# A change to a kernel

A Trainium2 kernel in raw Bass. Each change is traced through the code before it is run; then its result is given, and at the end why.

## The inputs

From the reference program:

~~~python
D_MODEL = 1024
BATCH = 1
SEQ = 256
DEPTH = 2
P_DIM = 256
NORM_EPS = 1e-6
MLA_HEADS = 8
MLA_Q_RANK = 384
MLA_KV_RANK = 256
MLA_NOPE = 64
MLA_ROPE = 32
MLA_V = 64
ROPE_THETA = 10000.0
Q_BLOCK = 128
DIL_CONFIGS = ((128, 1), (512, 4), (2048, 16))
DIL_GROUPS = len(DIL_CONFIGS)
DIL_HEADS_PER_GROUP = 8
DIL_HEADS = DIL_GROUPS * DIL_HEADS_PER_GROUP
DIL_HEAD_DIM = 64
DIL_WIDTH = DIL_HEADS * DIL_HEAD_DIM
D_FF = 3584
N_EXPERTS = 8
TOP_K = 2
D_EXPERT = 3584
N_DENSE_LAYERS = (DEPTH + 1) // 2
N_MOE_LAYERS = DEPTH // 2
IN_WIDTHS = (MLA_Q_RANK, MLA_KV_RANK, MLA_ROPE, DIL_WIDTH, DIL_WIDTH, DIL_WIDTH, D_MODEL, D_MODEL)
D_IN = sum(IN_WIDTHS)
kernel_name = "hybrid_mla_dilated_moe_ple"
_drawn_inputs = setup_inputs
def setup_inputs(seed: int = 0) -> dict:
    key = jax.random.key(seed)
    keys = jax.random.split(key, 32)
    counter = iter(range(32))
    nk = lambda: keys[next(counter)]
    w = lambda shape, fan_in: jax.random.normal(nk(), shape, jnp.float32) * (fan_in ** -0.5)
    gain = lambda shape: 1.0 + 0.05 * jax.random.normal(nk(), shape, jnp.float32)
    start = jax.random.randint(nk(), (BATCH, 1), 0, 1024, dtype=jnp.int32)
    positions = start + jnp.arange(SEQ, dtype=jnp.int32)[None, :]
    return {
        "x": jax.random.normal(nk(), (BATCH, SEQ, D_MODEL), jnp.float32),
        "p": jax.random.normal(nk(), (DEPTH, BATCH, SEQ, P_DIM), jnp.float32),
        "positions": positions,
        "attn_norm": gain((DEPTH, D_MODEL)),
        "w_in": w((DEPTH, D_MODEL, D_IN), D_MODEL),
        "q_norm": gain((DEPTH, MLA_Q_RANK)),
        "w_uq": w((DEPTH, MLA_Q_RANK, MLA_HEADS * (MLA_NOPE + MLA_ROPE)), MLA_Q_RANK),
        "kv_norm": gain((DEPTH, MLA_KV_RANK)),
        "w_ukv": w((DEPTH, MLA_KV_RANK, MLA_HEADS * (MLA_NOPE + MLA_V)), MLA_KV_RANK),
        "w_br_mla": w((DEPTH, MLA_HEADS * MLA_V, D_MODEL), MLA_HEADS * MLA_V),
        "w_br_dil": w((DEPTH, DIL_HEADS_PER_GROUP * DIL_HEAD_DIM, D_MODEL), DIL_HEADS_PER_GROUP * DIL_HEAD_DIM),
        "w_out": w((DEPTH, D_MODEL, D_MODEL), D_MODEL),
        "ffn_norm": gain((DEPTH, D_MODEL)),
        "dense_w_gate": w((N_DENSE_LAYERS, D_MODEL, D_FF), D_MODEL),
        "dense_w_up": w((N_DENSE_LAYERS, D_MODEL, D_FF), D_MODEL),
        "dense_w_down": w((N_DENSE_LAYERS, D_FF, D_MODEL), D_FF),
        "router_w": w((N_MOE_LAYERS, D_MODEL, N_EXPERTS), D_MODEL),
        "router_b": 0.01 * jax.random.normal(nk(), (N_MOE_LAYERS, N_EXPERTS), jnp.float32),
        "moe_w_gate": w((N_MOE_LAYERS, N_EXPERTS, D_MODEL, D_EXPERT), D_MODEL),
        "moe_w_up": w((N_MOE_LAYERS, N_EXPERTS, D_MODEL, D_EXPERT), D_MODEL),
        "moe_w_down": w((N_MOE_LAYERS, N_EXPERTS, D_EXPERT, D_MODEL), D_EXPERT),
        "ple_norm": gain((DEPTH, D_MODEL)),
        "ple_w_gate": w((DEPTH, D_MODEL, D_MODEL), D_MODEL),
        "ple_w_proj": w((DEPTH, P_DIM, D_MODEL), P_DIM),
        "final_norm": gain((D_MODEL,)),
    }
def setup_inputs(seed=0):
    import zlib
    import numpy as np
    out = dict(_drawn_inputs(seed))
    spreads = {}
    factors = {'q_norm': 4.904, 'kv_norm': 3.171, 'router_b': 22.25, 'ple_norm': 3.361}
    for name, (base, spread) in spreads.items():
        noise = np.random.default_rng([zlib.crc32(name.encode()), seed]).standard_normal(out[name].shape)
        drawn = base * np.exp(spread * noise) if base else spread * noise
        out[name] = __import__('jax').numpy.asarray(drawn.astype(out[name].dtype))
    for name, factor in factors.items():
        out[name] = (out[name] * factor).astype(out[name].dtype)
    return out
~~~

## The kernel

This version passes the check below. Parts that the changes do not touch are left out, as marked.

~~~python
from contextlib import ExitStack
import numpy as np
import concourse.bass as bass
from concourse import mybir
F32 = mybir.dt.float32
F32R = mybir.dt.float32r
I32 = mybir.dt.int32
U32 = mybir.dt.uint32
ALU = mybir.AluOpType
ACT = mybir.ActivationFunctionType
AX = mybir.AxisListType
P = 128
D = 1024
S = 256
T = S // P
KD = D // P
CH = 512
# ... lines 18 to 25 left out
NF = FF // CH
NE = 8
# ... lines 28 to 31 left out
UPF = 12
# ... lines 33 to 47 left out
MLA_BATCHES = [(0, 0, 4), (0, 4, 4), (1, 0, 2), (1, 2, 2), (1, 4, 2), (1, 6, 2)]
DIL_BATCHES = [(t, h) for h in range(DH) for t in range(T)]
NB_M = len(MLA_BATCHES)
# ... lines 51 to 64 left out
def trunk_kernel(nc, x, p, positions, attn_norm, q_norm, kv_norm, ffn_norm, router_w, router_b, ple_norm,
                 final_norm, stream, out):
    ctx = ExitStack()
    with ctx:
        ctx.enter_context(nc.allow_non_contiguous_dma(reason="small transposing loads of positions"))
        base = (nc.sbuf_base + 63) // 64 * 64
# ... lines 71 to 73 left out
        def at(name, shape, dtype, offset):
            return nc.alloc_sbuf_tensor_at(name, shape, dtype=dtype, offset=offset)
# ... lines 76 to 88 left out
        xs = sb("xs", [P, T, D])
# ... lines 90 to 95 left out
        ident = sb("ident", [P, P])
        iota = sb("iota", [P, P])
# ... lines 98 to 106 left out
        rx = sb("rx", [P, 9, T])
        rq8 = sb("rq", [P, 2, T])
# ... lines 109 to 119 left out
        Tr = region(20480)
# ... lines 121 to 137 left out
        hnat = at("hnat", [P, T, D], F32, Tr)
# ... lines 139 to 164 left out
        hs_hi = at("hs_hi", [P, KD, P], F32R, Dr + 16384)
        hs_lo = at("hs_lo", [P, KD, P], F32R, Dr + 20480)
        e_sig = at("e_sig", [P, CH], F32, Dr + 24576)
        e_act = at("e_act", [P, CH], F32, Dr + 26624)
        eaT_hi = at("eaT_hi", [P, 4, P], F32R, Dr + 28672)
# ... lines 170 to 175 stand in the diff
        rw = at("rw", [P, KD, NE], F32, rt0)
        rw_hl = at("rw_hl", [P, KD, 2, NE], F32R, rt0 + 256)
        rb = at("rb", [P, NE], F32, rt0 + 768)
        lg = at("lg", [P, T, NE], F32, rt0 + 800)
        mx8 = at("mx8", [P, T, 8], F32, rt0 + 864)
# ... lines 181 to 183 left out
        oh2 = at("oh2", [P, T, NE], F32, rt0 + 1120)
        mask = at("mask", [P, T, NE], F32, rt0 + 1184)
        gts = at("gts", [P, T, NE], F32, rt0 + 1248)
        slot = at("slot", [P, T, NE], F32, rt0 + 1312)
        dv = at("dv", [P, T], F32, rt0 + 1376)
# ... lines 189 to 196 stand in the diff
        psg = at("psg", [P, T, D], F32, Dr)
        pp = (o_mla, o_dil)
        ps = ctx.enter_context(nc.psum_tensor("ps", [P, 8, CH], F32))
        def sem(name):
            return ctx.enter_context(nc.semaphore(name))
        raw_in = [sem(f"raw_in{j}") for j in range(RAW)]
        hi_done = sem("hi_done")
        lo_done = sem("lo_done")
        used = sem("used")
        LO0, US0 = 2 * RAW, RING
        x_in, x1_in, pos_in, const_ok = sem("x_in"), sem("x1_in"), sem("pos_in"), sem("const_ok")
        gain0_in, gain1_in, raw0_in = sem("gain0_in"), sem("gain1_in"), sem("raw0_in")
        gain_in, glat_in, p_in, rw_in = sem("gain_in"), sem("glat_in"), sem("p_in"), sem("rw_in")
        v_link, g_link = sem("v_link"), sem("g_link")
        ang_ok, trig_ok, rot_ok = sem("ang_ok"), sem("trig_ok"), sem("rot_ok")
        n_sq, n_ms, n_rs, n_hn = sem("n_sq"), sem("n_ms"), sem("n_rs"), sem("n_hn")
        n_tr, n_hi, n_lo = sem("n_tr"), sem("n_hi"), sem("n_lo")
        class Norm:
            def __init__(self, k):
                self.sq = n_sq
                self.hn = n_hn
                self.ms, self.rs, self.k = n_ms, n_rs, k
# ... lines 219 to 257 left out
                                                          ("sig", "t1", "act", "tr", "hi", "lo", "xadd"))
        (r_w, r_log, r_v, r_sg, r_msk, r_rank, r_np, hn_h, hn_l) = (sem("r_" + n) for n in (
            "w", "log", "v", "sg", "msk", "rank", "np", "hnh", "hnl"))
        (e_sigd, e_t1, e_actd, e_tr, e_hi, e_lo, e_sel, e_gath, e_hsh, e_hsl, e_st, e_stev, e_yhi, e_ylo,
# ... lines 262 to 267 stand in the diff
        def pair_blocks(b0, rows=P):
            return ps[0:rows, b0:b0 + 2, :].rearrange("p t (k j) -> p t k j", j=P)
        def od_half(dst, g):
            return dst[:, 2 * g:2 * g + 2, :].rearrange("p k (t j) -> p t k j", t=T)
# ... lines 272 to 285 left out
        def lat_groups(dst):
            ds, banks = [], []
# ... lines 288 to 307 left out
        def _(sp):
            xv = x.rearrange("a (t p) d -> p (a t) d", p=P)
            sp.dma_start(xs[:, :, 0:CH], xv[:, :, 0:CH]).then_inc(x_in, 16)
# ... lines 311 to 314 left out
            sp.dma_start(xs[:, :, CH:D], xv[:, :, CH:D]).then_inc(x1_in, 16)
            sp.dma_start(gain[:, CH:D], attn_norm[0, CH:D].partition_broadcast(P)).then_inc(gain1_in, 16)
            def load(s, src, ds=0):
                sp.wait_ge(lo_done, 2 * s + 2 + ds)
# ... lines 319 to 346 left out
        def _(g):
# ... lines 348 to 356 left out
            def link(ins):
                gl[0] += 1
                ins.then_inc(g_link, 1)
                g.wait_ge(g_link, gl[0])
# ... lines 361 to 363 left out
            def power_attn(i):
                n = layers[i].n1
                link(power(n))
                g.tensor_tensor(rq8[:, i, :], rx[:, n.k, :], eighth[:], ALU.mult).then_inc(n.rs, 1)
            def power_lat(n):
                g.wait_ge(n.ms, n.k + 1)
                g.tensor_tensor(rstd[:], ms[:, 0:4], nhalf[:, 0:4], ALU.pow).then_inc(n.rs, 1)
# ... lines 371 to 377 left out
            g.sem_inc(const_ok, 1)
# ... lines 379 to 390 left out
            g.sem_inc(const_ok, 1)
# ... lines 392 to 397 left out
            def dist_masks():
                g.wait_ge(trig_ok, 1)
                for m in range(DG):
                    link(g.affine_select(out=dist[:, m, :], in_=dist[:, m, :], compare_op=ALU.is_ge, fill=BIG,
                                         base=P, pattern=[[-1, 256]], channel_multiplier=1))
                link(g.affine_select(out=dist[:, 0, :], in_=dist[:, 0, :], compare_op=ALU.is_ge, fill=BIG,
                                     base=0, pattern=[[1, 256]], channel_multiplier=-1))
            def rotate(dst, t, n):
                x1, x2 = dst[:, :, 0:16], dst[:, :, 16:32]
                c = cos[:, t, :].unsqueeze(1).to_broadcast([P, n, 16])
                s = sin[:, t, :].unsqueeze(1).to_broadcast([P, n, 16])
                g.tensor_tensor(rt[:, 0, 0:n, :], x1, c, ALU.mult)
                g.tensor_tensor(rt[:, 1, 0:n, :], x2, s, ALU.mult)
                g.tensor_tensor(rt[:, 2, 0:n, :], x2, c, ALU.mult)
# ... lines 412 to 417 stand in the diff
                    g.wait_ge(y.n1.hn, y.n1.g + 4)
                    load_gain(ffn_norm[i])
                    power_attn(i)
                power_lat(y.nl)
# ... lines 422 to 431 left out
                g.sem_inc(y.rope_q, 1)
                for t in range(T):
                    link(g.tensor_copy(knat[:, t, :, NOPE:HQK], krope[:, t, :].unsqueeze(1).to_broadcast([P, MH, ROPE])))
                g.sem_inc(y.rope_k, 1)
                g.wait_ge(y.nl.hn, y.nl.g + 4)
# ... lines 437 to 444 left out
                if i == 0:
                    link(power(y.n2))
                    g.tensor_tensor(r2[:], rx[:, y.n2.k, :], rx[:, y.n2.k, :], ALU.mult).then_inc(y.n2.rs, 1)
                else:
# ... lines 449 to 454 stand in the diff
            power(nfin).then_inc(nfin.rs, 1)
        @block.scalar
        def _(a):
            cur = [0]
            def split_to(n, dyn=0, de=0, kinds=None):
                while cur[0] < n:
                    u = cur[0]
                    s = u // 2
                    if u == 0:
                        a.wait_ge(raw0_in, 16)
                    else:
                        a.wait_ge(raw_in[s % RAW], 16 * (s // RAW + 1) + de)
                    a.wait_ge(used, dyn + u + 1)
                    src, dst = unit_views(u, raw, hi)
                    a.activation(dst, src, ACT.Copy).then_inc(hi_done, 1)
                    cur[0] += 1
            def square_lat(n):
                for j, (src, spare) in enumerate(lat_pairs()):
                    a.activation(spare, src, ACT.Square, accum_out=ss[:, j:j + 1]).then_inc(n.sq, 1)
            def square(n, h, sem=None, base=0):
                for j in (2 * h, 2 * h + 1):
                    t = groups[j][1]
                    if sem is None:
                        a.wait_ge(n.hn, n.g + j + 1)
                    else:
                        a.wait_ge(sem, base + j + 1)
                    a.activation(junk[:, j, :], xs[:, t, CH * h:CH * h + CH], ACT.Square,
                                 accum_out=ss[:, j:j + 1]).then_inc(n.sq, 1)
            def round_groups(trs, his, dsts, banks, base=0):
                for j, (dst, bank) in enumerate(zip(dsts, banks)):
                    a.wait_ge(trs, base + j + 1)
                    a.activation(dst, bank, ACT.Copy).then_inc(his, 1)
            def hT_round(n, h):
                dsts, banks = hT_groups(hT_hi)
                for j in (2 * h, 2 * h + 1):
                    a.wait_ge(n.tr, n.g + j + 1)
                    a.activation(dsts[j], banks[j], ACT.Copy).then_inc(n.hi, 1)
            def scale_ready(n):
                a.wait_ge(n.rs, n.k + 1)
            def col(n, t):
                return rx[:, n.k, t:t + 1]
            def done(u, dyn=0):
                a.wait_ge(used, dyn + u + 1 + US0)
            def attn(i, dyn=0, de=0):
# ... lines 499 to 510 left out
                for t in range(T):
                    a.activation(lat[:, t, CH:LAT + ROPE], ps[:, t, 0:160], ACT.Copy,
                                 scale=col(y.n1, t)).then_inc(y.ev_act, 1)
# ... lines 514 to 519 left out
                for j in range(3):
# ... lines 521 to 525 left out
                    for t in range(T):
                        a.activation(vd[:, t, CH * j:CH * j + CH], ps[:, 2 * (j % 2) + t, :], ACT.Copy,
                                     scale=col(y.n1, t)).then_inc(y.ev_act, 1)
# ... lines 529 to 549 left out
                def chunk_evac(j):
# ... lines 551 to 554 left out
                    for t in range(T):
                        a.activation(chunk[:, j % 2, t, :], ps[:, bank + t, :], ACT.Copy,
                                     scale=rq8[:, i, t:t + 1] if j < 3 else col(y.n1, t)).then_inc(y.ev_act, 1)
                def exps(n):
# ... lines 559 to 561 left out
                    nh, w = (MLA_BATCHES[n][2], 128 * (MLA_BATCHES[n][0] + 1)) if n < NB_M else (
# ... lines 563 to 582 left out
                def gate_evac(j, func, sig):
                    done(b + U_G + 4 * j + 3)
                    for t in range(T):
                        a.activation(gates[:, j // 2, t, CH * (j % 2):CH * (j % 2) + CH], ps[:, GATE_BANKS[t], :], func,
                                     scale=col(y.n1, t)).then_inc(sig, 1)
# ... lines 588 to 629 left out
                his, banks = hT_groups(hT_hi)
# ... lines 631 to 650 left out
            def ple_gate(i, c, dyn=0):
# ... lines 652 to 654 left out
                for t in range(T):
                    a.activation(psg[:, t, CH * c:CH * c + CH], ps[:, 4 + 2 * c + t, :], ACT.Sigmoid,
                                 scale=col(y.n3, t)).then_inc(y.pev_act, 1)
# ... lines 658 to 663 left out
            def f_sigmoid(u, dyn, n):
                a.wait_ge(used, dyn + u + 1 + US0)
                a.activation(f_sig[:, 0, :], ps[:, 0, :], ACT.Sigmoid, scale=col(layers[0].n2, 0))
                a.activation(f_sig[:, 1, :], ps[:, 1, :], ACT.Sigmoid, scale=col(layers[0].n2, 1)).then_inc(f_sigd, 1)
            def f_round(n):
                a.wait_ge(f_tr, n)
                a.activation(tok_blocks(faT_hi, 4), pair_blocks(6), ACT.Copy).then_inc(f_hi, 1)
# ... lines 671 to 675 left out
            with a.Fori(0, NF - 1) as j:
                ub = b + 8
                dj, dr = j * UPF, j * 16
# ... lines 679 to 709 left out
            n2 = layers[1].n2
            scale_ready(n2)
            for t in range(T):
                a.activation(hn_hi[:, t, :], hnat[:, t, :], ACT.Copy, scale=col(n2, t)).then_inc(hn_h, 1)
# ... lines 714 to 716 left out
            a.activation(w12[:, 1, :], dv[:], ACT.Sigmoid, scale=-1.0).then_inc(r_sg, 1)
            proj_out(1)
            a.wait_ge(r_np, 1)
            npv = a.value_load(npass[0:1, 0:1], min_val=1, max_val=2)
            b = FF0[1]
# ... lines 722 to 736 stand in the diff
                    split_to(ub + 7, dyn, dr)
                    a.wait_ge(e_actd, ch + 1)
                    done(ub + 3, dyn)
# ... lines 740 to 787 stand in the diff
            cur[0] = g0
            split_to(g0 + 3, **kw)
            hT_round(n3, 0)
# ... lines 791 to 800 left out
            for t in range(T):
                m = hnat[:, t, 0:CH]
                a.activation(m, m, ACT.Copy, scale=col(nfin, t)).then_inc(fin_act, 1)
        @block.vector
        def _(v):
            cur = [0]
            vl = [0]
            def link(ins):
                vl[0] += 1
                ins.then_inc(v_link, 1)
                v.wait_ge(v_link, vl[0])
            def split_to(n, dyn=0):
                while cur[0] < n:
                    u = cur[0]
                    v.wait_ge(hi_done, dyn + u + 1)
                    src, h = unit_views(u, raw, hi)
                    _, dst = unit_views(u, raw, lo)
                    v.tensor_tensor(dst, src, h, ALU.subtract).then_inc(lo_done, 1)
                    cur[0] += 1
            def done(u, dyn=0):
                v.wait_ge(used, dyn + u + 1 + US0)
            def lat_norm(n, ngain):
                v.wait_ge(n.sq, n.g + 4)
                v.tensor_scalar(ms[:, 0:2], ss[:, 0:2], 1.0 / QR, EPS, ALU.mult, ALU.add)
                v.tensor_scalar(ms[:, 2:4], ss[:, 2:4], 1.0 / KVR, EPS, ALU.mult, ALU.add).then_inc(n.ms, 1)
                v.wait_ge(n.rs, n.k + 1)
                v.wait_ge(glat_in, ngain)
                for c0, c1, col in ((0, QR, 0), (QR, LAT, 2)):
                    for t in range(T):
                        m = lat[:, t, c0:c1]
                        v.scalar_tensor_tensor(out=m, in0=m, scalar=rstd[:, col + t:col + t + 1], in1=glat[:, c0:c1],
                                               op0=ALU.mult, op1=ALU.mult).then_inc(n.hn, 1)
            def x_gain(n, j):
                h, t = groups[j][0], groups[j][1]
                c = slice(CH * h, CH * h + CH)
                v.tensor_tensor(hnat[:, t, c], xs[:, t, c], gain[:, c], ALU.mult).then_inc(n.hn, 1)
# ... lines 837 to 893 left out
            def attn(i, dyn=0):
# ... lines 895 to 930 left out
                def prep(n):
# ... lines 932 to 935 left out
                    if n < NB_M:
                        t, h0, nh = MLA_BATCHES[n]
# ... lines 938 to 954 left out
                def normalise(n):
                    v.wait_ge(y.pv, n + 1)
                    o = ps[:, 6, :]
                    if n < NB_M:
                        t, h0, nh = MLA_BATCHES[n]
# ... lines 960 to 1162 left out
            n2 = layers[1].n2
            v.wait_ge(n2.rs, n2.k + 1)
            v.wait_ge(hn_h, 1)
            v.scalar_tensor_tensor(out=hn_lo[:, 0, :], in0=hnat[:, 0, :], scalar=col(n2, 0), in1=hn_hi[:, 0, :],
                                   op0=ALU.mult, op1=ALU.subtract).then_inc(hn_l, 1)
# ... lines 1168 to 1179 left out
            v.tensor_tensor(dv[:], mx8[:, :, 0], mx8[:, :, 1], ALU.subtract).then_inc(r_v, 1)
# ... lines 1181 to 1184 left out
            v.tensor_tensor(mask[:], oh1[:], oh2[:], ALU.add).then_inc(r_msk, 1)
# ... lines 1186 to 1191 left out
            link(v.scalar_tensor_tensor(out=slot[:], in0=ps[:, RANK, 0:2 * NE].rearrange("p (t e) -> p t e", e=NE),
                                        scalar=1.0, in1=mask[:], op0=ALU.add, op1=ALU.mult))
            v.tensor_scalar(slot[:], slot[:], -1.0, None, ALU.add)
            link(v.tensor_reduce(tot[:], ps[:, RANK, 2 * NE:3 * NE], AX.X, ALU.max))
            v.tensor_scalar(npass[:], tot[0:1, :], float(P), 1.0, ALU.is_gt, ALU.add).then_inc(r_np, 1)
# ... lines 1197 to 1203 stand in the diff
                                   op0=ALU.mult, op1=ALU.subtract).then_inc(hn_l, 1)
            v.wait_ge(r_np, 1)
            npv = v.value_load(npass[0:1, 0:1], min_val=1, max_val=2)
# ... lines 1207 to 1225 stand in the diff
                def up(ch, u, dyn):
# ... lines 1227 to 1237 stand in the diff
                                    ALU.subtract).then_inc(e_lo, 1)
# ... lines 1239 to 1297 stand in the diff
            dyn = (npv - 1) * (UPE * NE)
# ... lines 1299 to 1305 stand in the diff
            hT_rest(n3, 0)
            split_to(g0 + 3, dyn)
# ... lines 1308 to 1313 stand in the diff
            mean_square(nfin)
            v.wait_ge(nfin.rs, nfin.k + 1)
            for t in range(T):
                m = hnat[:, t, CH:D]
                v.tensor_scalar(m, m, col(nfin, t), None, ALU.mult).then_inc(fin_vec, 1)
        @block.tensor
        def _(pe):
# ... lines 1321 to 1344 left out
            def turn_tiles(src, trs, ready, base, which=(0, 1, 2, 3)):
                for j in which:
                    h, t = groups[j]
                    pe.wait_ge(ready, base + j + 1)
# ... lines 1349 to 1353 left out
            def attn(i, dyn=0):
# ... lines 1355 to 1413 left out
                def scores(n):
# ... lines 1415 to 1419 left out
                    if n < NB_M:
                        t, h0, nh = MLA_BATCHES[n]
# ... lines 1422 to 1447 left out
                def values(n):
# ... lines 1449 to 1451 left out
                    if n < NB_M:
                        t, h0, nh = MLA_BATCHES[n]
# ... lines 1454 to 1574 left out
            n2 = layers[0].n2
# ... lines 1576 to 1617 left out
            n2 = layers[1].n2
            pe.wait_ge(layers[1].plo, 1)
            pe.wait_ge(n2.lo, n2.g + 2)
# ... lines 1621 to 1624 left out
            for h in range(2):
                pe.wait_ge(n2.lo, n2.g + 2 * h + 2)
# ... lines 1627 to 1639 left out
            pe.matmul(ps[:, RANK, 2 * NE:3 * NE], ones[:], mask[:, 0, :], start=True, stop=False)
            pe.matmul(ps[:, RANK, 2 * NE:3 * NE], ones[:], mask[:, 1, :], start=False, stop=True).then_inc(r_rank, 1)
            pe.wait_ge(r_np, 1)
            npv = pe.value_load(npass[0:1, 0:1], min_val=1, max_val=2)
# ... lines 1644 to 1651 stand in the diff
                            pe.wait_ge(layers[1].pout, 4)
                        for k in range(KD):
                            for t in range(T):
                                ins = pe.matmul(ps[:, banks[k // 4], P * (k % 4):P * (k % 4) + P],
                                                src[:, t, P * k:P * k + P], sel[:, t, :], start=(t == 0), stop=(t == T - 1))
                    ins.then_inc(e_gath, 1)
                def turn(ch):
                    pe.wait_ge(e_actd, ch + 1)
                    for k in range(4):
                        ins = pe.transpose(ps[:, 6, P * k:P * k + P], e_act[:, P * k:P * k + P], ident[:])
                    ins.then_inc(e_tr, 1)
# ... lines 1663 to 1711 stand in the diff
                    unit(b + m, dq, hs_hi, hs_lo, (2, CH), 2 * m, (0,), 0, m == 0, m == 3)
# ... lines 1713 to 1739 stand in the diff
                        ins = pe.matmul(o, st, y_lo[:, CH * c:CH * c + CH], start=False, stop=True)
                    ins.then_inc(e_scat, 1)
            dyn = (npv - 1) * (UPE * NE)
            n3, g0 = layers[1].n3, PLG0[1]
            turn_tiles(hnat, n3.tr, e_hn, npv * 2, (0, 1))
# ... lines 1745 to 1749 left out
def weight_stream(w):
    stream = np.zeros((N_SLABS, P, SLAB), np.float32)
    at = [0]
# ... lines 1753 to 1783 left out
    def ffn(experts, before_last_down=None):
        steps = [(e, f) for e in experts for f in range(NF)]
# ... lines 1786 to 1824 left out
~~~

## The check

Each version is built for the chip and then run in the instruction-level simulator with its race detector on. The run must end, and the outputs must be finite and agree with the reference within bounds. A version can fail by a data race, a semaphore race, a deadlock, NaN or inf, wrong values, a read of memory that it has not written, or a refusal by the build. The simulator fills memory that was never written with NaN and refuses most reads of bytes that still belong to an earlier tile.

## Change 1, to the kernel above

~~~diff
--- before.py
+++ after.py
@@ -170,6 +170,11 @@
         eaT_lo = at("eaT_lo", [P, 4, P], F32R, Dr + 30720)
         y_hi = at("y_hi", [P, D], F32R, Dr + 32768)
         y_lo = at("y_lo", [P, D], F32R, Dr + 36864)
+        hnf = at("hnf", [P, T, D], F32, Tr + 8192)
+        hsn = at("hsn", [P, D], F32, Tr + 16384)
+        ysb = at("ysb", [P, D], F32, Tr)
+        hbuf = nc.dram_tensor("hbuf", (S + P, D), F32, kind="Internal").ap()
+        ybuf = nc.dram_tensor("ybuf", (S + P, D), F32, kind="Internal").ap()
         sel = at("sel", [P, T, P], F32R, Dr + 40960)
         selT = at("selT", [P, S], F32R, Dr + 41984)
         rt0 = Dr + 43008
@@ -189,8 +194,15 @@
         w12 = at("w12", [P, 2, T], F32, rt0 + 1408)
         tot = at("tot", [P, 1], F32, rt0 + 1440)
         npass = at("npass", [1, 1], I32, rt0 + 1472)
-        gcol = at("gcol", [P, T], F32, rt0 + 1504)
-        gslot = at("gslot", [P, 1], F32, rt0 + 1536)
+        gtok = at("gtok", [P, T, 2], F32, rt0 + 1504)
+        gcur = at("gcur", [P, 1], F32, rt0 + 1536)
+        toki = at("toki", [P, T], I32, rt0 + 1568)
+        dump = at("dump", [P, 1], F32, rt0 + 1600)
+        meta = at("meta", [P, 2], F32, rt0 + 1632)
+        found = at("found", [P, 2], F32, rt0 + 1760)
+        spare = at("spare", [P, 1], F32, rt0 + 1664)
+        idx_in = at("idx_in", [P, 1], U32, rt0 + 1696)
+        idx_out = at("idx_out", [P, 1], U32, rt0 + 1728)
         pnat = at("pnat", [P, T, PD], F32, Dr + 49152)
         peT_hi = at("peT_hi", [P, 2, S], F32R, Dr + 51200)
         peT_lo = at("peT_lo", [P, 2, S], F32R, Dr + 53248)
@@ -262,6 +274,10 @@
          e_scat, e_xadd, e_hn) = (sem("e_" + n) for n in (
              "sig", "t1", "act", "tr", "hi", "lo", "sel", "gath", "hsh", "hsl", "st", "stev", "yhi", "ylo",
              "scat", "xadd", "hn"))
+        hy_in, rows_in, rows_out, x_back, x_kept = (sem(n) for n in (
+            "hy_in", "rows_in", "rows_out", "x_back", "x_kept"))
+        e_tok, e_meta, e_found, e_gate, e_ht, e_nh, e_nl, e_y = (sem("e_" + n) for n in (
+            "tok", "meta", "found", "gate", "ht", "nh", "nl", "y"))
         out_done, fin_act, fin_vec = sem("out_done"), sem("fin_act"), sem("fin_vec")
         def tok_blocks(dst, n):
             return dst[:, 0:n, :].rearrange("p k (t j) -> p t k j", t=T)
@@ -412,6 +428,48 @@
                 link(g.tensor_tensor(rt[:, 3, 0:n, :], x1, s, ALU.mult))
                 g.tensor_tensor(x1, rt[:, 0, 0:n, :], rt[:, 1, 0:n, :], ALU.subtract)
                 link(g.tensor_tensor(x2, rt[:, 2, 0:n, :], rt[:, 3, 0:n, :], ALU.add))
+            def rows_of(buf):
+                return buf[0:S, :].rearrange("(t p) d -> p t d", p=P)
+            def expert_rows(n2):
+                g.wait_ge(n2.rs, n2.k + 1)
+                g.dma_start(rows_of(ybuf), xs[:]).then_inc(hy_in, 16)
+                g.dma_start(ybuf[S:S + P, :], xs[:, 0, :]).then_inc(hy_in, 16)
+                for t in range(T):
+                    link(g.tensor_scalar(hnf[:, t, :], hnat[:, t, :], rx[:, n2.k, t:t + 1], None, ALU.mult))
+                g.dma_start(rows_of(hbuf), hnf[:]).then_inc(hy_in, 16)
+                g.dma_start(hbuf[S:S + P, :], hnf[:, 0, :]).then_inc(hy_in, 16)
+                link(g.iota(toki[:], [[P, T]], base=1, channel_multiplier=1))
+                link(g.tensor_copy(gtok[:, :, 1], toki[:]))
+                link(g.tensor_scalar(dump[:], gtok[:, 0, 1:2], float(S), None, ALU.add))
+                g.sem_inc(e_tok, 1)
+                g.wait_ge(hy_in, 64)
+                g.wait_ge(r_np, 1)
+                npv = g.value_load(npass[0:1, 0:1], min_val=1, max_val=2)
+                with g.Fori(0, npv) as q:
+                    def slots(n):
+                        g.wait_ge(e_found, q * NE + (n + 1))
+                        link(g.tensor_copy(meta[:], found[:]))
+                        link(g.tensor_scalar(spare[:], meta[:, 1:2], 0.0, None, ALU.is_equal))
+                        link(g.tensor_tensor(spare[:], spare[:], dump[:], ALU.mult))
+                        link(g.tensor_tensor(spare[:], spare[:], meta[:, 1:2], ALU.add))
+                        link(g.tensor_scalar(idx_in[:], spare[:], -1.0, None, ALU.add))
+                    def take(n):
+                        link(g.tensor_copy(idx_out[:], idx_in[:]))
+                        g.tensor_copy(gcur[:], meta[:, 0:1]).then_inc(e_gate, 1)
+                    slots(0)
+                    take(0)
+                    for e in range(NE - 1):
+                        slots(e + 1)
+                        g.indirect_dma_start(hsn[:], None, hbuf[:], bass.IndirectOffsetOnAxis(idx_in[:, 0:1], 0)).then_inc(rows_in, 16)
+                        g.wait_ge(e_y, q * (2 * NE - 2) + (2 * e + 2))
+                        g.indirect_dma_start(ybuf[:], bass.IndirectOffsetOnAxis(idx_out[:, 0:1], 0), ysb[:], None,
+                                             compute_op=ALU.add).then_inc(rows_out, 16)
+                        g.wait_ge(rows_out, q * (16 * NE - 16) + (16 * e + 16))
+                        take(e + 1)
+                    g.dma_start(xs[:], rows_of(ybuf)).then_inc(x_back, 16)
+                    g.wait_ge(e_xadd, q * 2 + 4)
+                    g.dma_start(rows_of(ybuf), xs[:]).then_inc(x_kept, 16)
+                    g.wait_ge(x_kept, q * 16 + 16)
             for i in range(2):
                 y = layers[i]
                 if i:
@@ -449,6 +507,8 @@
                     power(y.n2).then_inc(y.n2.rs, 1)
                 g.wait_ge(y.n2.hn, y.n2.g + 4)
                 load_gain(ple_norm[i])
+                if i == 1:
+                    expert_rows(y.n2)
                 g.wait_ge(y.n3.hn, y.n3.g + 4)
                 load_gain(attn_norm[1] if i == 0 else final_norm)
                 power(y.n3).then_inc(y.n3.rs, 1)
@@ -722,15 +782,20 @@
             with a.Fori(0, npv) as q:
                 dq = q * (UPE * NE)
                 rq = q * (16 * 7 * NE)
-                def gather_round(ex):
-                    a.wait_ge(e_gath, ex + 1)
+                def gather_round():
+                    a.wait_ge(e_gath, q + 1)
                     a.activation(hs_hi[:], ps[:, 6:8, :].rearrange("p b (k s) -> p (b k) s", s=P),
                                  ACT.Copy).then_inc(e_hsh, 1)
-                def step(ub, dyn, dr, ch, ex, first=False, sel_t=False, ysc=(), gath=None):
+                def rows_round(halves):
+                    for h in range(2):
+                        a.wait_ge(e_ht, halves + h + 1)
+                        a.activation(hs_hi[:, 4 * h:4 * h + 4, :], ps[:, 6 + h, :].rearrange("p (k s) -> p k s", s=P),
+                                     ACT.Copy).then_inc(e_nh, 1)
+                def step(ub, dyn, dr, ch, sel_t=False, metas=None, ysc=(), ex=None, halves=None):
                     cur[0] = ub
                     if 1 in ysc:
                         split_to(ub + 3, dyn, dr)
-                        y_round(1, ub - 1, dyn, ex)
+                        y_out(1, ub - 1, dyn, ex)
                     split_to(ub + 5, dyn, dr)
                     a.wait_ge(e_tr, ch)
                     a.activation(eaT_hi[:], ps[:, 6, :].rearrange("p (k s) -> p k s", s=P), ACT.Copy).then_inc(e_hi, 1)
@@ -740,48 +805,55 @@
                     a.activation(e_sig[:], ps[:, 0, :], ACT.Sigmoid).then_inc(e_sigd, 1)
                     split_to(ub + 10, dyn, dr)
                     if sel_t:
-                        a.wait_ge(e_st, ex + 1)
-                        a.activation(selT[:], ps[:, 7, 0:S], ACT.Copy)
-                        a.activation(gslot[:], ps[:, 7, S:S + 1], ACT.Copy).then_inc(e_stev, 1)
+                        a.wait_ge(e_st, q + 1)
+                        a.activation(selT[:], ps[:, 7, 0:S], ACT.Copy).then_inc(e_stev, 1)
+                    if metas is not None:
+                        a.wait_ge(e_meta, metas)
+                        a.activation(found[:], ps[:, 7, 0:2], ACT.Copy).then_inc(e_found, 1)
                     if 0 in ysc:
-                        y_round(0, ub + 5, dyn, ex)
+                        y_out(0, ub + 5, dyn, ex)
                     split_to(ub + 12, dyn, dr)
-                    if gath is not None:
-                        gather_round(gath)
-                def y_round(c, u, dyn, ex):
+                    if halves is not None:
+                        rows_round(halves)
+                def y_out(c, u, dyn, ex):
                     done(u, dyn)
-                    a.wait_ge(e_stev, ex + 1)
-                    a.activation(y_hi[:, CH * c:CH * c + CH], ps[:, 4 + c, :], ACT.Copy, scale=gslot[:, 0:1]).then_inc(e_yhi, 1)
+                    a.wait_ge(e_gate, ex + 1)
+                    a.activation(ysb[:, CH * c:CH * c + CH], ps[:, 4 + c, :], ACT.Copy, scale=gcur[:, 0:1]).then_inc(e_y, 1)
+                def y_round(c, u, dyn):
+                    done(u, dyn)
+                    a.wait_ge(e_gate, q * NE + NE)
+                    a.activation(y_hi[:, CH * c:CH * c + CH], ps[:, 4 + c, :], ACT.Copy, scale=gcur[:, 0:1]).then_inc(e_yhi, 1)
                 cur[0] = b
                 split_to(b + 3, dq, rq)
-                gather_round(q * NE)
+                gather_round()
                 split_to(b + 7, dq, rq)
                 done(b + 3, dq)
                 a.wait_ge(e_actd, q * (NF * NE) + 1)
                 a.activation(e_sig[:], ps[:, 0, :], ACT.Sigmoid).then_inc(e_sigd, 1)
                 split_to(b + 8, dq, rq)
-                step(b + 8, dq, rq, q * (NF * NE) + 1, q * NE)
+                step(b + 8, dq, rq, q * (NF * NE) + 1, metas=q * NE + 1)
+                a.wait_ge(e_gate, q * NE + 1)
                 with a.Fori(0, NE - 1) as e:
                     dyn = e * UPE + dq
                     dr = e * 112 + rq
                     ch0 = q * (NF * NE) + e * NF
                     ex = q * NE + e
                     for f in range(2, NF):
-                        step(b + 20 + 12 * (f - 2), dyn, dr, ch0 + f, ex, sel_t=(f == 2),
-                             gath=(ex + 1) if f == NF - 1 else None)
-                    step(b + 80, dyn, dr, ch0 + NF, ex, ysc=(0,))
-                    step(b + 92, dyn, dr, ch0 + NF + 1, ex, ysc=(1,))
+                        step(b + 20 + 12 * (f - 2), dyn, dr, ch0 + f, metas=(q * NE + e + 2) if f == 3 else None,
+                             halves=(q * (2 * NE - 2) + 2 * e) if f == NF - 1 else None)
+                    step(b + 80, dyn, dr, ch0 + NF, ysc=(0,), ex=ex)
+                    step(b + 92, dyn, dr, ch0 + NF + 1, ysc=(1,), ex=ex)
                 bl = b + UPE * (NE - 1)
                 el = NE - 1
                 for f in range(2, NF):
-                    step(bl + 20 + 12 * (f - 2), dq, rq, q * (NF * NE) + (el * NF + f), q * NE + el, sel_t=(f == 2))
+                    step(bl + 20 + 12 * (f - 2), dq, rq, q * (NF * NE) + (el * NF + f), sel_t=(f == 2))
                 cur[0] = bl + 80
                 split_to(bl + 81, dq, rq)
                 a.wait_ge(e_tr, q * (NF * NE) + NE * NF)
                 a.activation(eaT_hi[:], ps[:, 6, :].rearrange("p (k s) -> p k s", s=P), ACT.Copy).then_inc(e_hi, 1)
                 split_to(bl + 84, dq, rq)
-                y_round(0, bl + 81, dq, q * NE + el)
-                y_round(1, bl + 83, dq, q * NE + el)
+                y_round(0, bl + 81, dq)
+                y_round(1, bl + 83, dq)
             dyn, de = (npv - 1) * (UPE * NE), (npv - 1) * (16 * 7 * NE)
             n3, g0 = layers[1].n3, PLG0[1]
             kw = dict(dyn=dyn, de=de)
@@ -1197,7 +1269,7 @@
             def build(e):
                 for t in range(T):
                     v.tensor_scalar(sel[:, t, :], iota[:], slot[:, t, bass.ds(e, 1)], None, ALU.is_equal)
-                v.tensor_copy(gcol[:].unsqueeze(2), gts[:, :, bass.ds(e, 1)]).then_inc(e_sel, 1)
+                v.tensor_copy(gtok[:, :, 0:1], gts[:, :, bass.ds(e, 1)]).then_inc(e_sel, 1)
             build(0)
             v.wait_ge(hn_h, 2)
             v.scalar_tensor_tensor(out=hn_lo[:, 1, :], in0=hnat[:, 1, :], scalar=col(n2, 1), in1=hn_hi[:, 1, :],
@@ -1207,19 +1279,19 @@
             b = FF0[1]
             with v.Fori(0, npv) as q:
                 dq = q * (UPE * NE)
-                def gather_copy(ex):
-                    v.wait_ge(e_gath, ex + 1)
+                def gather_copy():
+                    v.wait_ge(e_gath, q + 1)
                     v.tensor_copy(hs_lo[:].rearrange("p (b k) s -> p b k s", b=2),
                                   ps[:, 2:4, :].rearrange("p b (k s) -> p b k s", s=P)).then_inc(e_hsl, 1)
-                def y_rest(c, ex):
-                    v.wait_ge(e_yhi, ex * 2 + (c + 1))
-                    v.scalar_tensor_tensor(out=y_lo[:, CH * c:CH * c + CH], in0=ps[:, 4 + c, :], scalar=gslot[:, 0:1],
+                def rows_rest(halves):
+                    for h in range(2):
+                        v.wait_ge(e_nh, halves + h + 1)
+                        v.tensor_tensor(hs_lo[:, 4 * h:4 * h + 4, :], ps[:, 6 + h, :].rearrange("p (k s) -> p k s", s=P),
+                                        hs_hi[:, 4 * h:4 * h + 4, :], ALU.subtract).then_inc(e_nl, 1)
+                def y_rest(c):
+                    v.wait_ge(e_yhi, q * 2 + (c + 1))
+                    v.scalar_tensor_tensor(out=y_lo[:, CH * c:CH * c + CH], in0=ps[:, 4 + c, :], scalar=gcur[:, 0:1],
                                            in1=y_hi[:, CH * c:CH * c + CH], op0=ALU.mult, op1=ALU.subtract).then_inc(e_ylo, 1)
-                def x_add(ex):
-                    v.wait_ge(e_scat, ex + q + 1)
-                    for t, banks in ((0, ps[:, 2:4, :]), (1, ps[:, 6:8, :])):
-                        m = xs[:, t, :].rearrange("p (c n) -> p c n", c=2)
-                        v.tensor_tensor(m, m, banks, ALU.add).then_inc(e_xadd, 1)
                 def gate_up(ch):
                     v.wait_ge(e_sigd, ch + 1)
                     v.tensor_tensor(e_sig[:], e_sig[:], ps[:, 0, :], ALU.mult).then_inc(e_t1, 1)
@@ -1227,11 +1299,8 @@
                     done(u, dyn)
                     v.wait_ge(e_t1, ch + 2)
                     v.tensor_tensor(e_act[:], e_sig[:], ps[:, 1, :], ALU.mult).then_inc(e_actd, 1)
-                def step(ub, dyn, ch, ex, ysc=(), scat=False, sel_next=None, gath=None):
+                def step(ub, dyn, ch, sel_next=None, metas=None, halves=None):
                     cur[0] = ub
-                    if 1 in ysc:
-                        split_to(ub + 3, dyn)
-                        y_rest(1, ex)
                     split_to(ub + 5, dyn)
                     v.wait_ge(e_hi, ch)
                     v.tensor_tensor(eaT_lo[:], ps[:, 6, :].rearrange("p (k s) -> p k s", s=P), eaT_hi[:],
@@ -1239,59 +1308,55 @@
                     split_to(ub + 8, dyn)
                     gate_up(ch)
                     split_to(ub + 10, dyn)
-                    if 0 in ysc:
-                        y_rest(0, ex)
-                    if scat:
-                        x_add(ex)
                     if sel_next is not None:
-                        v.wait_ge(e_st, ex + 1)
+                        v.wait_ge(e_meta, metas)
                         build(sel_next)
                     split_to(ub + 12, dyn)
                     up(ch, ub + 9, dyn)
-                    if gath is not None:
-                        gather_copy(gath)
+                    if halves is not None:
+                        rows_rest(halves)
                 cur[0] = b
                 split_to(b + 3, dq)
-                gather_copy(q * NE)
+                gather_copy()
                 split_to(b + 8, dq)
                 ch = q * (NF * NE)
                 gate_up(ch)
                 up(ch, b + 7, dq)
-                step(b + 8, dq, ch + 1, q * NE)
+                step(b + 8, dq, ch + 1)
                 with v.Fori(0, NE - 1) as e:
                     dyn = e * UPE + dq
                     ch0 = q * (NF * NE) + e * NF
-                    ex = q * NE + e
                     for f in range(2, NF):
-                        step(b + 20 + 12 * (f - 2), dyn, ch0 + f, ex, sel_next=(e + 1) if f == 4 else None,
-                             gath=(ex + 1) if f == NF - 1 else None)
-                    step(b + 80, dyn, ch0 + NF, ex, ysc=(0,))
-                    step(b + 92, dyn, ch0 + NF + 1, ex, ysc=(1,), scat=True)
+                        step(b + 20 + 12 * (f - 2), dyn, ch0 + f, sel_next=(e + 1) if f == 2 else None,
+                             metas=q * NE + e + 1, halves=(q * (2 * NE - 2) + 2 * e) if f == NF - 1 else None)
+                    step(b + 80, dyn, ch0 + NF)
+                    step(b + 92, dyn, ch0 + NF + 1)
                 bl = b + UPE * (NE - 1)
                 el = NE - 1
                 for f in range(2, NF):
-                    step(bl + 20 + 12 * (f - 2), dq, q * (NF * NE) + (el * NF + f), q * NE + el)
+                    step(bl + 20 + 12 * (f - 2), dq, q * (NF * NE) + (el * NF + f))
                 cur[0] = bl + 80
                 split_to(bl + 81, dq)
                 v.wait_ge(e_hi, q * (NF * NE) + NE * NF)
                 v.tensor_tensor(eaT_lo[:], ps[:, 6, :].rearrange("p (k s) -> p k s", s=P), eaT_hi[:],
                                 ALU.subtract).then_inc(e_lo, 1)
                 split_to(bl + 83, dq)
-                v.wait_ge(e_st, q * NE + NE)
+                v.wait_ge(e_st, q + 1)
                 v.tensor_scalar(slot[:], slot[:], -float(P), None, ALU.add).then_inc(r_msk, 1)
                 v.wait_ge(r_msk, q + 2)
                 build(0)
                 split_to(bl + 84, dq)
-                y_rest(0, q * NE + el)
-                y_rest(1, q * NE + el)
+                y_rest(0)
+                y_rest(1)
+                v.wait_ge(x_back, q * 16 + 16)
                 for c in range(2):
-                    v.wait_ge(e_scat, q * (NE + 1) + (NE + c))
+                    v.wait_ge(e_scat, q * 2 + (c + 1))
                     for t in range(T):
                         m = xs[:, t, CH * c:CH * c + CH]
                         ins = v.tensor_tensor(m, m, ps[:, 2 + 4 * t + c, :], ALU.add)
                     ins.then_inc(e_xadd, 1)
                     if c == 0:
-                        v.wait_ge(e_xadd, q * (2 * NE) + (2 * NE + 1))
+                        v.wait_ge(e_xadd, q * 2 + 3)
                         gain_ready(layers[1].n3)
                         for t in range(T):
                             v.tensor_tensor(hnat[:, t, 0:CH], xs[:, t, 0:CH], gain[:, 0:CH], ALU.mult).then_inc(e_hn, 1)
@@ -1299,7 +1364,7 @@
             n3, g0 = layers[1].n3, PLG0[1]
             cur[0] = g0
             v.sem_inc(n3.hn, 2)
-            v.wait_ge(e_xadd, npv * (2 * NE) + 2)
+            v.wait_ge(e_xadd, npv * 2 + 2)
             for j in range(2, 4):
                 x_gain(n3, j)
             split_to(g0 + 1, dyn)
@@ -1308,6 +1373,7 @@
             hT_rest(n3, 1)
             mean_square(n3)
             split_to(g0 + 7, dyn)
+            v.wait_ge(x_kept, npv * 16)
             ple_gate(1, 0, nfin)
             split_to(g0 + 8, dyn)
             ple_gate(1, 1, nfin)
@@ -1644,8 +1710,8 @@
             b = FF0[1]
             with pe.Fori(0, npv) as q:
                 dq = q * (UPE * NE)
-                def gather(ex):
-                    pe.wait_ge(e_sel, ex + 1)
+                def gather():
+                    pe.wait_ge(e_sel, q * NE + 1)
                     for src, banks in ((hn_hi, (6, 7)), (hn_lo, (2, 3))):
                         if src is hn_lo:
                             pe.wait_ge(hn_l, 2)
@@ -1663,49 +1729,51 @@
                 def down(u, dyn, c, first, last):
                     for m in range(2):
                         unit(u + m, dyn, eaT_hi, eaT_lo, (2, CH), 2 * m, (4 + c,), 0, first and m == 0, last and m == 1)
-                def scatter(ex):
-                    pe.wait_ge(e_ylo, ex * 2 + 4)
-                    for t, banks in ((0, (2, 3)), (1, (6, 7))):
-                        for c in range(2):
-                            pe.matmul(ps[:, banks[c], :], selT[:, P * t:P * t + P], y_hi[:, CH * c:CH * c + CH], start=True, stop=False)
-                            ins = pe.matmul(ps[:, banks[c], :], selT[:, P * t:P * t + P], y_lo[:, CH * c:CH * c + CH], start=False, stop=True)
-                    ins.then_inc(e_scat, 1)
-                def step(ub, dyn, ch, ex, fd, scat=False, sel_t=False, gath=None, new=None):
-                    if new is not None:
-                        pe.wait_ge(e_hsl, new + 1)
-                        pe.wait_ge(e_hsh, new + 1)
+                def slot_rows(n):
+                    pe.wait_ge(e_tok, 1)
+                    pe.wait_ge(e_sel, n)
+                    for t in range(T):
+                        ins = pe.matmul(ps[:, 7, 0:2], sel[:, t, :].bitcast(F32), gtok[:, t, :],
+                                        start=(t == 0), stop=(t == T - 1))
+                    ins.then_inc(e_meta, 1)
+                def rows_turn(n):
+                    pe.wait_ge(rows_in, n)
+                    for h in range(2):
+                        for k in range(4):
+                            ins = pe.transpose(ps[:, 6 + h, P * k:P * k + P], hsn[:, P * (4 * h + k):P * (4 * h + k) + P], ident[:])
+                        ins.then_inc(e_ht, 1)
+                def step(ub, dyn, ch, fd, free=None, sel_t=False, metas=None, rows=None, halves=None):
+                    if halves is not None:
+                        pe.wait_ge(e_nl, halves + 1)
                     pe.wait_ge(e_t1, ch + 1)
                     unit(ub, dyn, hs_hi, hs_lo, (2, CH), 0, (0,), 0, True, False)
                     unit(ub + 1, dyn, hs_hi, hs_lo, (2, CH), 2, (0,), 0, False, False)
-                    if sel_t:
-                        pe.wait_ge(e_xadd, ex * 2 + 2)
                     turn(ch)
+                    if halves is not None:
+                        pe.wait_ge(e_nl, halves + 2)
                     unit(ub + 2, dyn, hs_hi, hs_lo, (2, CH), 4, (0,), 0, False, False)
                     unit(ub + 3, dyn, hs_hi, hs_lo, (2, CH), 6, (0,), 0, False, True)
                     pe.wait_ge(e_lo, ch)
-                    if fd == 0:
-                        pe.wait_ge(e_ylo, ex * 2 + (4 if scat else 2))
+                    if free is not None:
+                        pe.wait_ge(free[0], free[1] + 1)
                     down(ub + 4, dyn, 0, fd == 0, fd == NF - 1)
                     if sel_t:
                         for t in range(T):
-                            pe.transpose(ps[:, 7, P * t:P * t + P], sel[:, t, :].bitcast(F32), ident[:])
-                        for t in range(T):
-                            ins = pe.matmul(ps[:, 7, S:S + 1], sel[:, t, :].bitcast(F32), gcol[:, t:t + 1],
-                                            start=(t == 0), stop=(t == T - 1))
+                            ins = pe.transpose(ps[:, 7, P * t:P * t + P], sel[:, t, :].bitcast(F32), ident[:])
                         ins.then_inc(e_st, 1)
-                    if scat:
-                        scatter(ex)
+                    if metas is not None:
+                        slot_rows(metas)
                     for m in range(4):
                         unit(ub + 6 + m, dyn, hs_hi, hs_lo, (2, CH), 2 * m, (1,), 0, m == 0, m == 3)
-                    if gath is not None:
-                        pe.wait_ge(e_stev, ex + 1)
-                        gather(gath)
+                    if rows is not None:
+                        rows_turn(rows)
+                    if free is not None:
+                        pe.wait_ge(free[0], free[1] + 2)
                     down(ub + 10, dyn, 1, fd == 0, fd == NF - 1)
-                ex0 = q * NE
-                pe.wait_ge(e_xadd, ex0 * 2 + 2)
-                gather(ex0)
-                pe.wait_ge(e_hsl, ex0 + 1)
-                pe.wait_ge(e_hsh, ex0 + 1)
+                pe.wait_ge(e_xadd, q * 2 + 2)
+                gather()
+                pe.wait_ge(e_hsl, q + 1)
+                pe.wait_ge(e_hsh, q + 1)
                 ch = q * (NF * NE)
                 pe.wait_ge(e_t1, ch + 1)
                 for m in range(4):
@@ -1713,27 +1781,27 @@
                 pe.wait_ge(e_actd, ch + 1)
                 for m in range(4):
                     unit(b + 4 + m, dq, hs_hi, hs_lo, (2, CH), 2 * m, (1,), 0, m == 0, m == 3)
-                step(b + 8, dq, ch + 1, ex0, 0)
+                step(b + 8, dq, ch + 1, 0, free=(e_ylo, q * 2), metas=q * NE + 1)
                 with pe.Fori(0, NE - 1) as e:
                     dyn = e * UPE + dq
                     ch0 = q * (NF * NE) + e * NF
-                    ex = q * NE + e
+                    halves = q * (2 * NE - 2) + 2 * e
                     for f in range(2, NF):
-                        step(b + 20 + 12 * (f - 2), dyn, ch0 + f, ex, f - 1, sel_t=(f == 2),
-                             gath=(ex + 1) if f == NF - 1 else None)
-                    step(b + 80, dyn, ch0 + NF, ex, NF - 1, new=ex + 1)
-                    step(b + 92, dyn, ch0 + NF + 1, ex, 0, scat=True)
+                        step(b + 20 + 12 * (f - 2), dyn, ch0 + f, f - 1, metas=(q * NE + e + 2) if f == 3 else None,
+                             rows=(q * (16 * NE - 16) + 16 * e + 16) if f == NF - 1 else None)
+                    step(b + 80, dyn, ch0 + NF, NF - 1, halves=halves)
+                    step(b + 92, dyn, ch0 + NF + 1, 0, free=(e_y, halves))
                 bl = b + UPE * (NE - 1)
                 el = NE - 1
                 for f in range(2, NF):
-                    step(bl + 20 + 12 * (f - 2), dq, q * (NF * NE) + (el * NF + f), q * NE + el, f - 1, sel_t=(f == 2))
+                    step(bl + 20 + 12 * (f - 2), dq, q * (NF * NE) + (el * NF + f), f - 1, sel_t=(f == 2))
                 chl = q * (NF * NE) + NE * NF
                 turn(chl)
                 pe.wait_ge(e_lo, chl)
                 down(bl + 80, dq, 0, False, True)
                 down(bl + 82, dq, 1, False, True)
                 for c in range(2):
-                    pe.wait_ge(e_ylo, (q * NE + el) * 2 + (3 + c))
+                    pe.wait_ge(e_ylo, q * 2 + (3 + c))
                     for t in range(T):
                         o, st = ps[:, 2 + 4 * t + c, :], selT[:, P * t:P * t + P]
                         pe.matmul(o, st, y_hi[:, CH * c:CH * c + CH], start=True, stop=False)
~~~

### Trace

1. The diff, in order.
 - Buffers: `hnf`, `hsn`, `ysb` in Tr; DRAM `hbuf`, `ybuf`; small tiles `gtok` to `found` at rt0+1504 to rt0+1768.
 - Semaphores: thirteen new ones.
 - Pool: `expert_rows`, with indirect gather from `hbuf` and accumulating scatter to `ybuf`.
 - ScalarE: `rows_round`, `found`, `y_out`, `y_round`.
 - VectorE: `build` writes `gtok`; `rows_rest`; fewer `e_xadd`; waits on `x_back` and `x_kept`.
 - TensorE: `slot_rows` (bank 7), `rows_turn` (banks 6, 7); `scatter` removed.

2. Space. `ysb` covers Tr..+4096, `hnf` +8192..16384, `hsn` +16384..20480, exactly `region(20480)`. `found` ends at Dr+44776, below `pnat` at Dr+49152. Other Tr tiles are left out. `ysb` overlaps `hnat[:,0,:]`, so that overlap needs tracing.

3. Does `ysb` overwrite `hnat` early? Pool links its `hnf` multiplications before `take(0)` increments `e_gate`, and `y_out` waits `e_gate, ex + 1`. ScalarE's own `hn_hi` reads increment `hn_h`, whose count of 2 VectorE awaits before its last `hn_lo` read. VectorE's `hn_lo` reads precede `hn_l` 2, which TensorE awaits in `gather`; `y_out` awaits later TensorE units by `done`. At the pass end VectorE writes `hnat` after `x_back`, issued after the last `rows_out` wait. In pass 1 the new `ysb` writes follow TensorE's `e_xadd` 4, incremented after pass 0's `hnat` writes. Each direction has a wait.

4. Initial counts. The old code waited `e_xadd` at 2 and `e_ylo` at 2 before any expert finished, so both start at 2. New `free=(e_ylo, q*2)` waits 1, 2 at q=0 and 3, 4 at q=1; `y_rest` adds two per pass. The final product waits 3 and 4 at q=0. `e_xadd` goes 2→3→4: VectorE waits 3, Pool waits 4, the next pass waits 4, and the tail waits `npv*2+2`. `e_scat` waits 1, 2, then 3, 4. All agree.

5. Selection counts. The first `build(0)` gives `e_sel` 1; each of seven trips adds one and the pass end one, so q=1 starts at 9, as `gather` wants. TensorE `slot_rows` waits 1 at b+8, then 2 (e=0), 5 (e=3), 8 (e=6). VectorE builds e+1 at f=2 after `e_meta` e+1, when TensorE has finished with `sel` and `gtok`. `e_meta`, `e_found` and `e_gate` gain 8 per pass. The end `build(0)` waits `e_st, q + 1`, after the last transposes.

6. Can ScalarE overwrite `found` before Pool reads it? The first is followed by `a.wait_ge(e_gate, q * NE + 1)`. Later ones are separated by `rows_round`: its `e_ht` needs `rows_in`, which Pool issues after linked `slots(e+1)`. That holds for e=0, e=3 and e=6, and into the next pass.

7. Values of `meta`. The iota gives p+128t+1. A live slot yields gate and token+1; an empty one yields zeros, `dump` adds 257+p, and the index is 256+p. These rows of both DRAM buffers are written first, and `hy_in` 64 is awaited for all four transfers. The Trainium skill's DMA page demands unique scatter indices: a token appears once per expert and the padding rows differ by partition.

8. Pool dependencies. Each step producing an operand for the next one, indices included, is linked. `gcur` is not, but Pool does not read it; ScalarE waits `e_gate`, and VectorE follows through `e_yhi`. The next `meta` write after the `gcur` copy is a same-partition write after read. The skill's GPSIMD page says each core finishes its share of one instruction before the next, and both touch the same partitions, so the order stands.

9. Row buffers. Does a gather hit `hsn` while it is transposed? Gather e+1 needs the `found` made after TensorE's f=3 in the next trip, later than its f=6 `rows_turn`, and matrix instructions complete in order. `rows_in` is 16 at e=0, 64 at e=3, 112 at e=6, then 128 at the next pass: 16*NE-16 = 112. `ysb` is not rewritten until `take(e+1)`, after `rows_out`; `idx_out` also changes only then.

10. Banks 6 and 7. At f=6, `e_lo` has released the `turn` contents of bank 6 before `rows_turn`. Bank 7's `found` copy precedes the gather that `rows_in` reports. Step b+80 waits `e_nl` +1 before touching `hs` and before `turn` writes bank 6, then +2 before slices 4 to 7. The first `slot_rows` follows the `e_hsh` wait. The next, at f=3 of e=0, is ordered by ScalarE's later `e_hi`, VectorE's `e_lo` and TensorE's wait in step b+20. `selT` in bank 7 is evacuated before `y_hi`, and the final products await `e_ylo`.

11. Banks 4 and 5. `y_out(0)` awaits unit b+85, and TensorE reuses bank 4 at b+96 after `e_y` 2e+1. `y_out(1)` awaits b+91, and bank 5 is reused after 2e+2. At e=6 these are 13 and 14; Pool's wait is also 14. The next pass offsets by 14.

12. Deadlock? For expert 0: `found` 1 → `take(0)` → `found` 2 at f=3 → gather → `rows_turn` at f=6 → halves → b+80 → `y_out(0)` → b+92 → `y_out(1)` → scatter → `take(1)`. Nothing earlier awaits something later. `rows_turn` does not need `rows_round`, and `y_out` for expert 1 is a whole trip later. `take(7)` comes before `y_round` and needs only expert 6's output. Pool reaches its loop after loading the n3 gain, so `gain_ready` is met.

13. `xs` and `ybuf`. The first copy follows `n2.hn` +4, later than the attention adds. `x_back` fills `xs` after all seven scatters; VectorE waits 16, then 32. Pool waits `e_xadd` 4, copies back and awaits `x_kept`; VectorE's next additions wait the second `x_back`, and `ple_gate` waits `x_kept, npv * 16`. Passing `xs` through DRAM keeps expert 7's contribution once.

14. Legality. Pool touches only SBUF and DRAM. `rows_rest` has one PSUM input. `sel` is bitcast to F32 against F32 `gtok`. Accumulation is issued from Pool, as the DMA page of the Trainium skill requires. `gtok`'s two columns have different writers, VectorE and Pool, but disjoint bytes; TensorE waits `e_tok` and `e_sel`.

15. No fault was found in the printed lines. The riskiest access is `ysb` over `hnat` together with its asynchronous reader, closed by `a.wait_ge(e_gate, ex + 1)` and Pool's `rows_out` wait. What remains is the left-out occupants of Tr+8192 onward. The forecast is that the version passes.

Verdict before the run: it passes the check (chance of passing: 77 in 100).

### Result

The version failed with a data race.

~~~text
RaceCondition: Single-core race (core 0)
WRITE(meta_157) without proper synchronization with prior op READ(meta_157) which is Pool instruction #142, but this WRITE is only synchronized with Pool instructions through #141.
Prior Instruction I-729 :  PL TensorCopy wait:S[g_link]>=60 out=[dt.float32@gcur_154_set:[[1, 128], [1, 1]]] in=[dt.float32@meta_157_set:[[2, 128], [1, 1]]]  update:S[e_gate]++1
Current Instruction I-733 :  PL TensorCopy wait:S[e_found]>=R[Pool_tmp_730] out=[dt.float32@meta_157_set:[[2, 128], [1, 2]]] in=[dt.float32@found_158_set:[[2, 128], [1, 2]]]  update:S[g_link]++1
~~~

## Trying a fix

The message pairs two Pool copies on `meta`. The prior one, instruction #142 (I-729), is `take`'s `g.tensor_copy(gcur[:], meta[:, 0:1])`, which reads `meta` and increments only `e_gate`. The current one, I-733, opens `slots` and overwrites both columns of `meta` after waiting for `e_found`. Pool has waited only for the linked `idx_out` copy before #142, `g_link` at 60, which covers it through #141. The new `e_found` value does not depend on #142 finishing. Step 8 trusted same-partition program order, but the check wants a completed wait. The unlinked `gcur` line set this off. A repair must make Pool observe #142. Waiting for its own `e_gate` in `take` covers every expert and the next pass's `slots(0)`. The other reused index and scratch tiles are already covered by links or DMA waits.

~~~diff
--- before.py
+++ after.py
@@ -457,4 +457,5 @@
                         link(g.tensor_copy(idx_out[:], idx_in[:]))
                         g.tensor_copy(gcur[:], meta[:, 0:1]).then_inc(e_gate, 1)
+                        g.wait_ge(e_gate, q * NE + (n + 1))
                     slots(0)
                     take(0)
~~~

`take(n)` is the only incrementer of `e_gate`, once per expert, so its count is `q * NE + (n + 1)`, including 8 after `take(7)` and 9 in pass 1. The wait needs only the copy directly before it, so it adds no cycle and no space. It orders the `meta` read before every later overwrite. The remaining risk is a hidden second race, most likely with a left-out tile in Tr or in the indirect transfers. Chance of passing: 77 in 100.

The patched version passed the check.

The run confirms that the new wait ends the reported race; the patched version was not run on a chip. The patch orders the pair with a real completion wait; it does not mend the `link` waits, which fail in a second pass.

"already covered by links" is false in a second pass, where `link` needs a target that grows with `q`.

## Why change 1 failed

The deciding rule is the race detector's: Pool program order alone does not order a write after a read. The read must be seen complete, directly or through a chain of waits.

The message gives the place by `g_link` at 60: that is the `idx_out` copy of `take(1)`, so the pair is `take(1)` with `slots(2)`. `take(0)` with `slots(1)` has a path through ScalarE's `a.wait_ge(e_gate, q * NE + 1)`, and `take(7)` with the next pass's `slots(0)` has one through `y_round`. From `take(1)` with `slots(2)` on, the `found` copy for e+2 follows only an `e_gate` wait of e, one short. The reported pair is the first from there.

Before the change Pool had no part here: ScalarE evacuated the gate into `gslot`, and `e_stev` and `e_xadd` ordered its use and its next write.

For this pair only the checker objects. Both copies start at partition 0 and cover the same partitions, and the Trainium skill's GPSIMD page lets a core start the next instruction only after its own share of the last.

The trace in hindsight. Step 8 met the exact pair, "The next `meta` write after the `gcur` copy", and closed it by core order on the chip. It assumed that the race detector grants that order. The kernel's habit of passing dependent Pool operations through `link`, and the bare `.then_inc(e_gate, 1)`, showed the missing wait; tracing `e_found` back through ScalarE would have shown `e_gate` one short for e from 1 to 6.

Step 8's "is linked" is of no use in a second pass. `link` uses a Python count, `g.wait_ge(g_link, gl[0])`, inside `g.Fori(0, npv)`. With `npv` 2, `g_link` has already reached every target in the loop when the second pass begins, so those waits hold nothing, in the patched version too. Nothing then shows the race detector that `idx_in` is complete when the indirect DMA reads it. This is inferred from the code; the result does not give `npv`, so the pass does not show that a second pass is safe. Step 6 rests on these links for the next pass too; the orders in step 9 come from the `e_found` and `rows_out` waits, whose targets advance with `q`. Step 15's "No fault" falls with them.

To carry over. When a Pool sequence is added, check every reuse of a scratch tile for a completion wait or an explicit drain that covers its last reader, directly or through a chain of waits, even on the same engine. Inside a runtime loop, check also that a wait for an increment made in the current trip has a target that advances with the loop variable.
